# A change to a kernel

A Trainium2 kernel in raw Bass. Each change is traced through the code before it is run; then its result is given, and at the end why.

## The inputs

From the reference program:

~~~python
D_MODEL = 1024
BATCH = 1
SEQ = 1024
DEPTH = 2
GRID_W = 64
CTX_LEN = 256
N_MIXERS = 2
D_INNER = D_MODEL
HEAD_DIM = 64
N_HEADS = D_INNER // HEAD_DIM
N_FGROUPS = 8
FGROUP_DIM = D_INNER // N_FGROUPS
LORA_DECAY = 64
LORA_ICLR = 64
LORA_VRES = 32
N_DIR = 2
N_TSHIFT = 6
N_FOURIER = (DEPTH + 1) // 2
N_RWKV = DEPTH // 2
RMS_EPS = 1e-6
GN_EPS = 64e-5
kernel_name = "fnet_rwkv7_sandwich_adaln_prefix_trunk"
_drawn_inputs = setup_inputs
def setup_inputs(seed: int = 0) -> dict:
    key = jax.random.key(seed)
    ks = iter(jax.random.split(key, 40))
    nrm = lambda shape, s: jax.random.normal(next(ks), shape, jnp.float32) * s
    nv = max(N_RWKV - 1, 0)
    return {
        "x": nrm((BATCH, SEQ, D_MODEL), 1.0),
        "c": nrm((BATCH, D_MODEL), 1.0),
        "ctx": nrm((BATCH, CTX_LEN, D_MODEL), 1.0),
        "c_ctx": nrm((D_MODEL,), 1.0),
        "mod_w": nrm((DEPTH, D_MODEL, 3 * D_MODEL), D_MODEL ** -0.5),
        "mod_b": nrm((DEPTH, 3 * D_MODEL), 0.02),
        "norm_pre": 1.0 + nrm((DEPTH, D_MODEL), 0.05),
        "norm_post": 1.0 + nrm((DEPTH, D_MODEL), 0.05),
        "f_w_in": nrm((N_FOURIER, D_MODEL, 2 * D_INNER), D_MODEL ** -0.5),
        "f_w_mix": nrm((N_FOURIER, N_FGROUPS, FGROUP_DIM, FGROUP_DIM), FGROUP_DIM ** -0.5),
        "f_b_mix": nrm((N_FOURIER, D_INNER), 0.02),
        "f_w_out": nrm((N_FOURIER, D_INNER, D_MODEL), D_INNER ** -0.5),
        "r_mu": jax.random.uniform(next(ks), (N_RWKV, N_TSHIFT, D_MODEL), jnp.float32),
        "r_w_in": nrm((N_RWKV, 4, D_MODEL, D_INNER), D_MODEL ** -0.5),
        "r_w0": jax.random.uniform(next(ks), (N_RWKV, N_DIR, D_INNER), jnp.float32, minval=-3.0, maxval=0.5),
        "r_w1": nrm((N_RWKV, N_DIR, D_MODEL, LORA_DECAY), D_MODEL ** -0.5),
        "r_w2": nrm((N_RWKV, N_DIR, LORA_DECAY, D_INNER), 0.5 * LORA_DECAY ** -0.5),
        "r_a0": nrm((N_RWKV, N_DIR, D_INNER), 0.5),
        "r_a1": nrm((N_RWKV, N_DIR, D_MODEL, LORA_ICLR), D_MODEL ** -0.5),
        "r_a2": nrm((N_RWKV, N_DIR, LORA_ICLR, D_INNER), LORA_ICLR ** -0.5),
        "r_v0": nrm((nv, D_INNER), 0.5),
        "r_v1": nrm((nv, D_MODEL, LORA_VRES), D_MODEL ** -0.5),
        "r_v2": nrm((nv, LORA_VRES, D_INNER), LORA_VRES ** -0.5),
        "r_k_k": 1.0 + nrm((N_RWKV, D_INNER), 0.1),
        "r_k_a": 1.0 + nrm((N_RWKV, D_INNER), 0.1),
        "r_r_k": nrm((N_RWKV, N_HEADS, HEAD_DIM), 0.1),
        "r_ln_w": 1.0 + nrm((N_RWKV, D_INNER), 0.05),
        "r_ln_b": nrm((N_RWKV, D_INNER), 0.01),
        "r_w_out": nrm((N_RWKV, D_INNER, D_MODEL), D_INNER ** -0.5),
    }
def setup_inputs(seed=0):
    import zlib
    import numpy as np
    out = dict(_drawn_inputs(seed))
    spreads = {}
    factors = {'f_b_mix': 3.676, 'r_ln_w': 2.852, 'r_ln_b': 40.768}
    for name, (base, spread) in spreads.items():
        noise = np.random.default_rng([zlib.crc32(name.encode()), seed]).standard_normal(out[name].shape)
        drawn = base * np.exp(spread * noise) if base else spread * noise
        out[name] = __import__('jax').numpy.asarray(drawn.astype(out[name].dtype))
    for name, factor in factors.items():
        out[name] = (out[name] * factor).astype(out[name].dtype)
    return out
~~~

## The kernel

This version passes the check below. Parts that the changes do not touch are left out, as marked.

~~~python
from contextlib import ExitStack
import numpy as np
import concourse.bass as bass
from concourse import mybir
F32 = mybir.dt.float32
I32 = mybir.dt.int32
AX = mybir.AxisListType.X
ALU = mybir.AluOpType
ACT = mybir.ActivationFunctionType
P = 128
D = 1024
KT = D // P
# ... lines 13 to 15 left out
HD = 64
LORA = 64
NDIR = 2
CH = 128
NCH = T // CH
# ... lines 21 to 37 left out
def build(nc, A):
    es = ExitStack()
    with es:
        held = []
        def sem(name):
            held.append(nc.alloc_semaphore(name=name))
            return held[-1]
# ... lines 45 to 57 left out
        v_d = dram("v_token_scratch", [KT * NCH, P, P])
# ... lines 59 to 61 left out
        ps = es.enter_context(nc.psum_tensor("ps", [P, 8, 512], F32))
# ... lines 63 to 66 left out
        ones = es.enter_context(nc.sbuf_tensor("ones", [P, P], F32))
        hones = es.enter_context(nc.sbuf_tensor("hones", [P, P], F32))
        ident = es.enter_context(nc.sbuf_tensor("ident", [P, P], F32))
# ... lines 70 to 108 left out
        with ExitStack() as ph:
            def sb(name, shape):
                return ph.enter_context(nc.sbuf_tensor(name, shape, F32))
# ... lines 112 to 133 left out
            BZ, BX, BY, BCU, BCZ = 0, 1, 2, 7, 5
# ... lines 135 to 161 left out
            with nc.Block() as block:
# ... lines 163 to 382 left out
                def _(pe):
# ... lines 384 to 436 left out
                    def product(g, i):
                        bank = {1: BX, 6: BX, 7: BX, 4: BX, 5: BY, 3: BY, 2: BZ}[i]
# ... lines 439 to 493 left out
        fo = l0.enter_context(nc.sbuf_tensor("k_feats", [P, 3, NDIR, T], F32))
# ... lines 495 to 498 left out
        with ExitStack() as ph:
            def sb(name, shape):
                return ph.enter_context(nc.sbuf_tensor(name, shape, F32))
# ... lines 502 to 508 left out
            rows = nb[0][:].rearrange("p k t -> p (k t)").rearrange("p (b t) -> p b t", b=2)
# ... lines 510 to 517 left out
            cols = lambda t: slice(t * P, t * P + P)
# ... lines 519 to 533 left out
            with nc.Block() as block:
# ... lines 535 to 547 left out
                def _(pe):
# ... lines 549 to 579 left out
                    def turn(n):
                        pe.wait_ge(dg_ready, n + 1)
                        if n >= 2:
                            pe.wait_ge(h_out, (n - 1) * KT)
                        for k in range(KT):
                            mm = pe.matmul(ps[:, hbank(n) + k // 4, k % 4 * P:k % 4 * P + P], xk[:, ORDER[n], k * P:k * P + P], dg[n % 4][:], start=True, stop=True)
                        mm.then_inc(t_mm, 1)
# ... lines 587 to 668 left out
                def _(v):
                    def scaled(n):
# ... lines 671 to 734 left out
        with ExitStack() as ph:
            def sb(name, shape):
                return ph.enter_context(nc.sbuf_tensor(name, shape, F32))
# ... lines 738 to 743 left out
            sa = [unit(3 + 2 * u, 2).rearrange("p (d t) -> p d t", d=NDIR) for u in range(2)]
# ... lines 745 to 750 left out
            four = lambda t: t[:, 0:2048].rearrange("p (k t) -> p k t", k=4)
# ... lines 752 to 771 left out
            BX, BY, BZ = (0, 5), (1, 6), (2, 7)
# ... lines 773 to 793 left out
            with nc.Block() as block:
# ... lines 795 to 906 left out
                def _(pe):
# ... lines 908 to 984 left out
                    def product(q, i):
                        u = q % 2
                        bank = {1: BX, 6: BX, 7: BX, 4: BX, 5: BY, 3: BY, 2: BZ}[i][u]
# ... lines 988 to 1139 left out
                def _(g):
# ... lines 1141 to 1149 left out
                    pairs = lambda t: t.rearrange("p (a b) e -> p a (b e)", b=2)
# ... lines 1151 to 1165 left out
                def _(v):
# ... lines 1167 to 1174 left out
                    def k_tile(j):
                        n = [0]
                        def count(ins):
                            n[0] += 1
                            ins.then_inc(kk_steps, 1)
                        k_ = kn[j % 2]
                        banks = ((ps[:, 3:5, :], pair(k_[:, 0:1024]), pair(fo[:, 2, 0, 0:1024])),
# ... lines 1182 to 1218 left out
                    def add(q, o):
                        u = q % 2
                        last, bank, name = {"11": (2, BZ, "p1"), "12": (3, BY, "u2"), "22": (7, BX, "p5")}[o]
# ... lines 1222 to 1238 left out
                    def mix_gate(lo, b, i):
                        v.wait_ge(p_mm, part_done(NPAIR - 1, i))
                        cols = slice(CTX + 512 * b, CTX + 512 * b + 512)
# ... lines 1242 to 1319 left out
        NL, NH = LAT // P, KT * 2
# ... lines 1321 to 1326 left out
        every = lambda a: a.unsqueeze(2).broadcast_to([P, NH, HD])
# ... lines 1328 to 1348 left out
        first = (load_tile, both_ways, head_sums, centre, squares, square_sums, deviation, inverse, by_deviation)
        scan(nc, es, sem, ps, A, fe_d, v_d, y_d, wl, first, ones, g_st)
        free_semaphores()
        with ExitStack() as ph:
            def sb(name, shape):
                return ph.enter_context(nc.sbuf_tensor(name, shape, F32))
            two = range(2)
            gl, t1 = ([sb(f"{n}{r}", [P] + s) for r in two] for n, s in (("gated", [KT, P]), ("last_scaled_out", [D])))
            x1 = sb("x1", [P, NL, D])
            pd, pb = sb("last_post_diag", [P, KT, P]), sb("last_post_rows", [P, D])
# ... lines 1359 to 1363 left out
            pd_ready, pb_mm, pb_out, o_mm, o_ss, o_root, o_inv, o_used, res, st = (sem(n) for n in (
# ... lines 1365 to 1367 left out
            with nc.Block() as block:
                @block.sync
                def _(sp):
# ... lines 1371 to 1376 left out
                    for n, t in enumerate(ORDER):
                        sp.wait_ge(res, n + 1)
                        sp.dma_start(A["out"][t], x1[:, t]).then_inc(st, 16)
                    sp.wait_ge(st, NL * 16)
                @block.tensor
                def _(pe):
                    def turn(n):
                        if n:
                            pe.wait_ge(normed, n)
                        if n >= 2:
                            pe.wait_ge(turned, (n - 1) * KT)
                        for k in range(KT):
                            mm = pe.transpose(tband(n, k), y[n % 2][:, k * P:k * P + P], ident[:])
                            if k % 4 == 3:
                                mm.then_inc(turn_mm, 1)
# ... lines 1392 to 1412 left out
                def _(act):
# ... lines 1414 to 1436 left out
                    for b in range(2):
                        act.activation(pb[:, b * 512:b * 512 + 512], ps[:, 2 + b, :], ACT.Copy).then_inc(pb_out, 1)
# ... lines 1439 to 1446 left out
                def _(g):
                    post_diag(g, 1, 0, pd[:], pd_ready)
                    for n, t in enumerate(ORDER):
# ... lines 1450 to 1452 left out
                        g.tensor_tensor(x1[:, t], t1[n % 2][:], x1[:, t], ALU.add).then_inc(res, 1)
                @block.vector
                def _(v):
# ... lines 1456 to 1471 left out
                    def gate(n):
                        r = n % 2
                        for i in two:
# ... lines 1475 to 1482 left out
                            v.tensor_tensor(gl[r][:, half], gl[r][:, half], gi[r][:, half], ALU.mult).then_inc(gated, 1)
                    def out(n):
# ... lines 1485 to 1489 left out
                        v.scalar_tensor_tensor(t1[n % 2][:], oband(n), rs[:, n:n + 1], pb[:], ALU.mult, ALU.mult).then_inc(o_used, 1)
# ... lines 1491 to 1500 left out
                            norm(n + 2)
CK = 64
# ... lines 1503 to 1519 stand in the diff
    return j * sum(n) + (full * sum(n) + sum(n[:rest]) + i)
def mirror(cc):
    c = cc % NCH
    return cc - c + (1 - c if c < 2 else NCH + 1 - c)
def scan(nc, es, sem, ps, A, fe_d, v_d, y_d, w_last, first, ones, gate_st):
    load_tile, both_ways, head_sums, centre, squares, square_sums, deviation, inverse, by_deviation = first
    ph = es.enter_context(ExitStack())
    def sb(name, shape, dt=F32):
        return ph.enter_context(nc.sbuf_tensor(name, shape, dt))
    two = range(2)
    B4 = 2 * NDIR
# ... lines 1531 to 1537 stand in the diff
    cum = [sb(f"cum{s}", [P, B4, CK]) for s in two]
# ... lines 1539 to 1553 stand in the diff
        "tile0_in", "tile0_sum", "tile0_means", "tile0_centred", "tile0_sq", "tile0_sq_sum", "tile0_root", "tile0_inv"))
    y1_in, y0_normed = sem("tile1_in"), sem("tile0_normed")
    tab_in, mask_in, decay_ones, mask_ready, msk = sem("scan_tab_in"), sem("mask_in"), sem("decay_ones"), sem("mask_ready"), sem("identities")
    warm = sb("exp_warm", [P, 1])
    ld_f, ld_v, y_st = [sem(f"feat_in{s}") for s in two], [sem(f"v_in{l}") for l in range(SETS)], [sem(f"y_stored{s}") for s in two]
    cum_ready, exp_ready, op_ready, sp_ready = sem("cum_ready"), sem("exp_ready"), sem("operands_ready"), sem("sp_ready")
    pa, pb, pr, psa, pst, py = (sem(n) for n in ("pe_first", "pe_second", "pe_r", "pe_sa", "pe_state", "pe_y"))
    aa, ab, ard, asa, ay = (sem(n) for n in ("act_first", "act_second", "act_r", "act_sa", "act_y"))
    da, db, drm, dst = (sem(n) for n in ("dve_first", "dve_second", "dve_rmask", "dve_state"))
# ... lines 1563 to 1568 stand in the diff
        if v > 0:
            eng.wait_ge(s, v)
    def chunk_done(eng, j, cc):
        if is_lat(cc):
            ge(eng, py, count("y", j, cc, 2))
        else:
# ... lines 1575 to 1584 stand in the diff
        return by_dir.rearrange("p d (i y) -> p d i y", y=2 * k)[:, :, :, 0:k]
    def runs(t, k):
# ... lines 1587 to 1593 stand in the diff
        return decays(cc, rows, 0, 134)[:, :, 0:132].rearrange("p d (b y) -> p d b y", y=66)[:, :, :, 0:CK]
    def upto(cc, rows):
        return decays(cc, rows, 1, 132)[:, :, 0:132].rearrange("p d (b y) -> p d b y", y=66)[:, :, :, 0:CK]
    def pend(cc, rows):
        return decays(cc, rows, 64, 69)[:, :, 0:67:66]
    def pend_turn(c, rows, sub):
        lo, step = (64, 135) if sub == 0 else (130, 3)
        return E1[lng(c)][rows, lo:lo + step + 1:step]
    with nc.Block() as block:
        @block.sync
        def _(sp):
            sp.dma_start(tab[:], A["stab"]).then_inc(tab_in, 16)
            def load_f(j, cc):
# ... lines 1607 to 1609 left out
                sp.dma_start(F[s][:, 640:1152], fe_d[j * NCH + mirror(cc), :, 3:7].rearrange("p f t -> p (f t)")).then_inc(ld_f[s], 16)
                if is_lat(cc):
                    sp.dma_start(F[s][:, 512:640], fe_d[j * NCH + cc, :, 7]).then_inc(ld_f[s], 16)
                    sp.dma_start(F[s][:, 1152:1280], fe_d[j * NCH + mirror(cc), :, 7]).then_inc(ld_f[s], 16)
# ... lines 1614 to 1624 stand in the diff
                for d, cc in ((0, c), (1, mirror(c))):
                    for h in two:
                        a = j * P + h * HD
                        sp.dma_start(y_d[cc - 2, :, d, a:a + HD].rearrange("(b t) v -> t b v", b=2), Y[s][own(h), 2 * d:2 * d + 2, :]).then_inc(y_st[s], 16)
# ... lines 1629 to 1654 left out
        def _(g):
            for l in range(SETS):
                g.memset(E1[l][:], 1.0).then_inc(decay_ones, 1)
# ... lines 1658 to 1688 stand in the diff
                    if c < NCH - 1:
                        state_scaled(j, c, 1)
                if ahead or c + 3 < NCH:
                    operands(j, c + 3)
# ... lines 1693 to 1696 left out
        def _(act):
            act.activation(warm[:], ones[:, 0:1], ACT.Exp)
            act.wait_ge(decay_ones, SETS)
            act.wait_ge(tab_in, 16)
            def identities(s):
                for e in [MT1[s]] + [TT[k][s] for k in LEVELS]:
                    act.activation(e[:], ident.unsqueeze(1).broadcast_to([P, B4, CK]), ACT.Copy).then_inc(msk, 1)
            identities(0)
            def exps(j, cc):
                s, l = par(cc), lng(cc)
                act.wait_ge(cum_ready, count("two", j, cc, 2))
                chunk_done(act, j, cc - SETS)
# ... lines 1709 to 1743 stand in the diff
                    second(j, c + 1, "m4")
                if Q_:
                    r(j, c, 0)
                if ahead or c + 3 < NCH:
# ... lines 1748 to 1772 stand in the diff
                for c in range(0 if j else -3, NCH):
# ... lines 1774 to 1777 left out
            deviation(act, 0).then_inc(y0_root, 1)
# ... lines 1779 to 1786 stand in the diff
                v.wait_ge(mask_ready, 1)
                v.wait_ge(msk, 2 * 6)
            def masked(k, cc, bank):
                lo = 256 + LEVELS.index(k) * 128
                return v.copy_predicated(changed(TT_cols[k][par(cc)], k), runs(mask[:, lo:lo + 128], k), changed(ps[:, bank, :], k))
            def cums(j, cc):
                s = par(cc)
                v.wait_ge(ld_f[s], j * 288 + (cc // NCH * 288 + 32 + cc % NCH // 2 * 64))
                ge(v, exp_ready, count("two", j, cc - 2, 2))
                v.tensor_tensor_scan(flat(cum[s][:, 0:2]), restart, F[s][:, 256:384], 0.0, ALU.mult, ALU.add).then_inc(cum_ready, 1)
# ... lines 1797 to 1841 stand in the diff
                    cums(j, c + 3)
                if j == 0 and c == -2:
# ... lines 1844 to 1876 stand in the diff
                if A_:
# ... lines 1878 to 1895 left out
        def _(pe):
# ... lines 1897 to 1912 stand in the diff
                    for h in two:
                        o = own(h)
                        mm = pe.matmul(out[o, b, :], L[o, b, :], R[o, b, :], start=True, stop=True)
                mm.then_inc(done, 1)
            def t2(j, cc):
# ... lines 1918 to 1924 stand in the diff
                level(lev(4), MT1[s], TT[2][s], pa)
# ... lines 1926 to 2031 stand in the diff
                    m2(j, a)
                if B_:
                    t(j, b, 32)
                if A_:
# ... lines 2036 to 2041 stand in the diff
                    period(j, c, j < KT - 1)
    ph.close()
def kernel(x, c, ctx, c_ctx, mod_w, mod_b, norm_pre, norm_post, f_w_in, f_w_mix, f_b_mix, f_w_out,
# ... lines 2045 to 2049 left out
    cols = lambda a: n(a).reshape(-1, P).T
# ... lines 2051 to 2059 left out
    ct, st = np.cos(tg) / np.sqrt(LAT), np.sin(tg) / np.sqrt(LAT)
    st[0] = np.sin(np.pi * np.arange(HALF + 1) / 2) / np.sqrt(LAT)
    both = lambda a, b: np.stack([a, b], axis=1).reshape(2, P, 2, -1).transpose(1, 0, 2, 3)
# ... lines 2063 to 2074 left out
    first_cols = lambda k, d: [c for c in range(CK) if c // k % 2 == d]
    level_cols = lambda m, k: np.concatenate([m[:, d, first_cols(k, d)] for d in (0, 0, 1, 1)], axis=1)
# ... lines 2077 to 2083 stand in the diff
        "vec": vec,
        "xt": np.ascontiguousarray(np.concatenate([n(ctx)[0], n(x)[0]], axis=0).T.reshape(KT, P, T)),
        "modw": np.ascontiguousarray(n(mod_w).reshape(2, KT, P, 3 * D)),
# ... lines 2087 to 2101 left out
~~~

## The check

Each version is built for the chip and then run in the instruction-level simulator with its race detector on. The run must end, and the outputs must be finite and agree with the reference within bounds. A version can fail by a data race, a semaphore race, a deadlock, NaN or inf, wrong values, a read of memory that it has not written, or a refusal by the build. The simulator fills memory that was never written with NaN and refuses most reads of bytes that still belong to an earlier tile.

## Change 1, to the kernel above

~~~diff
--- before.py
+++ after.py
@@ -1503,17 +1503,18 @@
 LEVELS = (2, 4, 8, 16, 32)
 NMASK = 256 + 128 * len(LEVELS)
 SETS = 5
+REG = {"r": 0, "st": 128, "sa": 256}
 PA = {"g0": 1, "g1": 2, "t2": 3, "m2": 4, "t4": 5}
 PB = {"m4": 1, "t8": 2, "m8": 3, "t16": 4, "m16": 5, "t32": 6, "mt32": 7}
-AA = {"at0": 1, "at1": 2, "bk": 3, "m2": 4}
+AA = {"n0": 1, "n1": 2, "m2": 3}
 AB = {"m4": 1, "m8": 2, "m16": 3, "xt": 4}
-DA = {"ak0": 1, "ak1": 2, "mt1": 3, "m1": 4, "t2": 5, "mt2": 6, "t4": 7}
+DA = {"x0": 1, "x1": 2, "mt1": 3, "m1": 4, "t2": 5, "mt2": 6, "t4": 7}
 DB = {"mt4": 1, "t8": 2, "mt8": 3, "t16": 4, "mt16": 5, "t32": 6}
 LAT_ONLY = lambda n: [0, 0] + [n] * (NCH - 2)
 PER = {"first": [len(PA)] * NCH, "second": [len(PB)] * NCH, "act_first": [len(AA)] * NCH, "act_second": [len(AB)] * NCH,
-       "dve_first": [len(DA)] * NCH, "dve_second": [len(DB)] * NCH, "two": [2] * NCH, "four": [4] * NCH,
-       "operands": [5, 5] + [6] * (NCH - 2), "rmask": LAT_ONLY(1), "y": LAT_ONLY(2),
-       "state": [2] * (NCH - 1) + [1], "scaled": [4] * (NCH - 1) + [2]}
+       "dve_first": [len(DA)] * NCH, "dve_second": [len(DB)] * NCH, "two": [2] * NCH,
+       "operands": [4, 4] + [5] * (NCH - 2), "rmask": LAT_ONLY(2), "y": LAT_ONLY(2),
+       "state": [2] * (NCH - 1) + [1]}
 def count(per, j, cc, i):
     n = PER[per]
     full, rest = divmod(cc, NCH)
@@ -1531,7 +1532,8 @@
     own = lambda h: slice(h * HD, (h + 1) * HD)
     other = lambda h: own(1 - h)
     tab = sb("scan_tab", [P, 576])
-    ident, strict, incl, restart = tab[:, 0:64], tab[:, 64:192], tab[:, 192:448], tab[:, 448:576]
+    ident, restart = tab[:, 0:64], tab[:, 448:576]
+    xmask = [tab[:, 64 + d * 192:256 + d * 192] for d in range(NDIR)]
     maskf = sb("mask_in", [P, NMASK])
     mask = sb("mask", [P, NMASK], I32)
     F = [sb(f"feat{s}", [P, 1792]) for s in two]
@@ -1539,15 +1541,18 @@
     E1 = [sb(f"decay{l}", [P, 272]) for l in range(SETS)]
     E3 = [sb(f"growth{s}", [P, B4, CK]) for s in two]
     bk = [sb(f"bk{s}", [P, B4, 2, CK]) for s in two]
-    ar = [sb(f"ar{l}", [P, B4, 4, CK]) for l in range(SETS)]
-    RBK, BKt, Q, Z = ([sb(f"{n}{l}", [P, 2, B4, CK]) for l in range(SETS)] for n in ("RBK", "BKt", "Q", "Z"))
-    AT, MT1, MT = ([sb(f"{n}{s}", [P, B4, CK]) for s in two] for n in ("AT", "MT1_", "MT"))
+    ar, NG, XG = ([sb(f"{n}{l}", [P, B4, 3, CK]) for l in range(SETS)] for n in ("ar", "NG", "XG"))
+    V = [sb(f"V{l}", [P, B4, CK]) for l in range(SETS)]
+    MT1 = [sb(f"MT1_{s}", [P, B4, CK]) for s in two]
+    MT = [sb(f"MT{q}", [P, B4, CK]) for q in range(3)]
     M_cols = [sb(f"M{s}", [P, B4 * CK + CK]) for s in two]
     TT_cols = {k: [sb(f"TT{k}_{s}", [P, B4 * CK + 2 * k]) for s in two] for k in LEVELS}
     blocks = lambda t: t[:, 0:B4 * CK].rearrange("p (b t) -> p b t", b=B4)
     M, TT = [blocks(t) for t in M_cols], {k: [blocks(t) for t in TT_cols[k]] for k in LEVELS}
     Rs = [sb(f"R{s}", [P, NDIR, CK]) for s in two]
     SP = sb("SP", [P, NDIR, CK])
+    S = [sb(f"S{s}", [P, NDIR, CK]) for s in two]
+    SA = [sb(f"SA{s}", [P, NDIR, CK]) for s in two]
     Y = [sb(f"Y{s}", [P, B4, CK]) for s in two]
     wl_in = sem("w_last_in")
     y0_in, y0_sum, y0_means, y0_centred, y0_sq, y0_sq_sum, y0_root, y0_inv = (sem(n) for n in (
@@ -1563,6 +1568,7 @@
     is_lat = lambda cc: cc % NCH >= 2
     par = lambda cc: cc % 2
     lng = lambda cc: cc % SETS
+    trd = lambda j, cc: (j * NCH + cc) % 3
     flat = lambda t: t.rearrange("p b t -> p (b t)")
     d4 = lambda a: a.rearrange("p (d b) t -> p d b t", d=2)
     def ge(eng, s, v):
@@ -1575,10 +1581,16 @@
             ge(eng, pst, count("state", j, cc, 2))
     def turn(sub, t):
         return t[:, 0:4:3] if sub == 0 else t[:, 1:3]
-    def gp(h, d, b):
-        return ps[:, 2 * h + d, b * 256:(b + 1) * 256].rearrange("p (c t) -> p c t", c=4)
-    def gcol(rows, banks, c):
-        return ps[rows, banks, :].rearrange("p e (b c t) -> p e b c t", b=2, c=4)[:, :, :, c, :]
+    def gp(rows, bank, b, n):
+        return ps[rows, bank, b * 192:b * 192 + n * CK]
+    def gall(bank, c0, c1):
+        return ps[:, bank, 0:384].rearrange("p (b x) -> p b x", b=2)[:, :, c0 * CK:c1 * CK]
+    def gout(t, d, c0, c1):
+        return t.rearrange("p b c t -> p b (c t)")[:, 2 * d:2 * d + 2, c0 * CK:c1 * CK]
+    def chain(sub, name):
+        return ps[:, 6 + sub, REG[name]:REG[name] + 2 * CK].rearrange("p (d t) -> p d t", d=2)
+    def ybank(sub):
+        return ps[:, 2 + sub, 0:2 * CK].rearrange("p (d t) -> p d t", d=2)
     lev = lambda bank: ps[:, bank, 0:256].rearrange("p (b t) -> p b t", b=B4)
     def changed(t, k):
         by_dir = t[:, 0:B4 * CK + 2 * k].rearrange("p (d x) -> p d x", d=2)[:, :, 0:2 * CK]
@@ -1587,7 +1599,6 @@
         return t.rearrange("p (d i x) -> p d i x", d=2, x=k)
     def x_cols(t):
         return t.rearrange("p b (h x) -> p (b h) x", h=2)[:, 1:7].rearrange("p (d h) x -> p d h x", d=2)[:, :, 0:3:2]
-    seq = lambda bank: ps[:, bank, 0:128].rearrange("p (d t) -> p d t", d=2)
     def decays(cc, rows, lo, ds):
         return E1[lng(cc)][rows, lo:lo + 2 * ds].rearrange("p (d x) -> p d x", d=2)
     def before(cc, rows):
@@ -1614,11 +1625,10 @@
             def load_v(j, cc):
                 l = lng(cc)
                 chunk_done(sp, j, cc - SETS)
-                for t in (Q, Z):
-                    for h in two:
-                        for d, c in ((0, cc), (1, mirror(cc))):
-                            sp.dma_start(t[l][other(h), h, 2 * d:2 * d + 2, :],
-                                         v_d[j * NCH + c, :, h * HD:(h + 1) * HD].rearrange("(b s) i -> s b i", b=2)).then_inc(ld_v[l], 16)
+                for h in two:
+                    for d, c in ((0, cc), (1, mirror(cc))):
+                        sp.dma_start(V[l][other(h), 2 * d:2 * d + 2, :],
+                                     v_d[j * NCH + c, :, h * HD:(h + 1) * HD].rearrange("(b s) i -> s b i", b=2)).then_inc(ld_v[l], 16)
             def store_y(j, c):
                 s = par(c)
                 sp.wait_ge(ay, count("y", j, c, 2))
@@ -1658,31 +1668,22 @@
             g.wait_ge(tab_in, 16)
             def state_scaled(j, c, sub):
                 l = lng(c)
-                g.wait_ge(dst, count("four", j, c, 2 * sub) + 2)
-                for h in two:
-                    if h == 1 and sub == 0:
-                        g.wait_ge(op_ready, count("operands", j, c + 3, 0) if j < KT - 1 else min(count("operands", j, c + 3, 0), count("operands", KT, 0, 0)))
-                    g.tensor_tensor(SP[own(h)], turn(sub, Q[l][own(h), h]),
-                                    pend_turn(c, own(h), sub).unsqueeze(2).broadcast_to([HD, NDIR, CK]),
-                                    ALU.mult).then_inc(sp_ready, 1)
+                g.wait_ge(dst, count("two", j, c, sub) + 1)
+                g.tensor_tensor(SP[:], S[sub][:], pend_turn(c, slice(0, P), sub).unsqueeze(2).broadcast_to([P, NDIR, CK]), ALU.mult).then_inc(sp_ready, 1)
             def operands(j, cc):
                 s, l = par(cc), lng(cc)
                 every = slice(0, P)
                 fe = lambda rows, lo, x: F[s][rows, lo:lo + 2 * x].rearrange("p (d x) -> p d x", d=2)[:, :, 0:P].rearrange("p d (b t) -> p d b t", b=2)
                 g.wait_ge(exp_ready, count("two", j, cc, 2))
-                if j or cc >= 3:
-                    g.wait_ge(sp_ready, count("scaled", j, cc - 3, 4 if cc % NCH != 2 else 2))
                 ge(g, pa, count("first", j, cc - 2, PA["g1"]))
                 for slot, lo in ((0, 128), (1, 0)):
                     g.tensor_tensor(d4(bk[s][:, :, slot, :]), fe(every, lo, 768), d4(E3[s][:]), ALU.mult).then_inc(op_ready, 1)
                 chunk_done(g, j, cc - SETS)
-                for d in range(NDIR):
-                    g.tensor_tensor(ar[l][:, 2 * d:2 * d + 2, 0::3, :], fe(every, 384, 256)[:, d].unsqueeze(2).broadcast_to([P, 2, 2, CK]),
-                                    before(cc, every)[:, d].unsqueeze(2).broadcast_to([P, 2, 2, CK]), ALU.mult).then_inc(op_ready, 1)
-                g.tensor_tensor(d4(ar[l][:, :, 2, :]), d4(ident.unsqueeze(1).broadcast_to([P, B4, CK])),
+                g.tensor_tensor(d4(ar[l][:, :, 0, :]), fe(every, 384, 256), before(cc, every), ALU.mult).then_inc(op_ready, 1)
+                g.tensor_tensor(d4(ar[l][:, :, 1, :]), d4(ident.unsqueeze(1).broadcast_to([P, B4, CK])),
                                 pend(cc, every).unsqueeze(3).broadcast_to([P, 2, 2, CK]), ALU.mult).then_inc(op_ready, 1)
                 if is_lat(cc):
-                    g.tensor_tensor(d4(ar[l][:, :, 1, :]), fe(every, 512, 640), upto(cc, every), ALU.mult).then_inc(op_ready, 1)
+                    g.tensor_tensor(d4(ar[l][:, :, 2, :]), fe(every, 512, 640), upto(cc, every), ALU.mult).then_inc(op_ready, 1)
             def period(j, c, ahead):
                 if c >= 0:
                     state_scaled(j, c, 0)
@@ -1709,35 +1710,30 @@
                 act.activation(E1[l][:, 0:264].rearrange("p (b y) -> p b y", y=66)[:, :, 1:CK + 1], cum[s][:], ACT.Exp, scale=-DECAY).then_inc(exp_ready, 1)
                 ge(act, op_ready, count("operands", j, cc - 2, 2))
                 act.activation(E3[s][:], cum[s][:], ACT.Exp, scale=DECAY).then_inc(exp_ready, 1)
-            def first_at(j, cc):
-                act.wait_ge(pa, count("first", j, cc, PA["g1"]))
-                for h in two:
-                    act.activation(d4(AT[par(cc)][own(h)]), gcol(own(h), slice(2 * h, 2 * h + 2), 3 * h), ACT.Copy).then_inc(aa, 1)
-            def first_bk(j, cc):
-                act.wait_ge(da, count("dve_first", j, cc, DA["ak1"]))
-                act.activation(BKt[lng(cc)][:].rearrange("p h (d b) t -> p (h d) b t", b=2), gcol(slice(0, P), slice(0, 4), 2), ACT.Copy).then_inc(aa, 1)
+            def first_n(j, cc, d):
+                act.wait_ge(pa, count("first", j, cc, PA[f"g{d}"]))
+                act.activation(gout(NG[lng(cc)], d, 0, 2), gall(0, 0, 2), ACT.Copy).then_inc(aa, 1)
             def first_m2(j, cc):
                 act.wait_ge(pa, count("first", j, cc, PA["m2"]))
                 act.activation(changed(M_cols[par(cc)], 2), changed(ps[:, 4, :], 2), ACT.Copy).then_inc(aa, 1)
             def second(j, cc, name):
                 act.wait_ge(pb, count("second", j, cc, PB["mt32" if name == "xt" else name]))
                 if name == "xt":
-                    act.activation(x_cols(MT[par(cc)]), x_cols(lev(5)), ACT.Copy).then_inc(ab, 1)
+                    act.activation(x_cols(MT[trd(j, cc)]), x_cols(lev(5)), ACT.Copy).then_inc(ab, 1)
                 else:
                     k = int(name[1:])
                     act.activation(changed(M_cols[par(cc)], k), changed(ps[:, 5, :], k), ACT.Copy).then_inc(ab, 1)
             def r(j, c, sub):
                 act.wait_ge(pr, count("two", j, c, sub + 1))
-                act.activation(Rs[sub][:], seq(6), ACT.Copy).then_inc(ard, 1)
+                act.activation(Rs[sub][:], chain(sub, "r"), ACT.Copy).then_inc(ard, 1)
             def sa(j, c, sub):
                 act.wait_ge(psa, count("two", j, c, sub + 1))
-                for h in two:
-                    act.activation(turn(sub, Z[lng(c)][own(h), h]), seq(7)[own(h)], ACT.Copy).then_inc(asa, 1)
+                act.activation(SA[sub][:], chain(sub, "sa"), ACT.Copy).then_inc(asa, 1)
             def y(j, c, sub):
                 if sub == 0:
                     ge(act, y_st[par(c)], j * 256 + (c - 2) // 2 * 64)
                 act.wait_ge(py, count("y", j, c, sub + 1))
-                act.activation(turn(sub, Y[par(c)]), seq(7), ACT.Copy).then_inc(ay, 1)
+                act.activation(turn(sub, Y[par(c)]), ybank(sub), ACT.Copy).then_inc(ay, 1)
             def period(j, c, ahead):
                 A_, B_, Q_ = c + 2 >= 0 and (ahead or c + 2 < NCH), c + 1 >= 0 and (ahead or c + 1 < NCH), c >= 0
                 if B_:
@@ -1748,25 +1744,26 @@
                     exps(j, c + 3)
                 if j == 0 and c == -2:
                     identities(1)
+                if A_:
+                    first_n(j, c + 2, 0)
                 if Q_:
                     sa(j, c, 0)
-                if A_:
-                    first_at(j, c + 2)
                 if B_:
                     second(j, c + 1, "m8")
                 if A_:
-                    first_bk(j, c + 2)
+                    first_n(j, c + 2, 1)
                 if Q_ and is_lat(c):
                     y(j, c, 0)
                 if Q_:
                     r(j, c, 1)
-                    sa(j, c, 1)
                 if B_:
                     second(j, c + 1, "m16")
+                if Q_:
+                    sa(j, c, 1)
+                if A_:
+                    first_m2(j, c + 2)
                 if Q_ and is_lat(c):
                     y(j, c, 1)
-                if A_:
-                    first_m2(j, c + 2)
                 if B_:
                     second(j, c + 1, "xt")
             for j in range(KT):
@@ -1779,8 +1776,7 @@
         @block.vector
         def _(v):
             v.wait_ge(tab_in, 16)
-            for h in two:
-                v.memset(turn(0, Q[0][own(h), h]), 0.0).then_inc(dst, 1)
+            v.memset(S[0][:], 0.0).then_inc(dst, 1)
             def masks():
                 v.wait_ge(mask_in, 16)
                 v.tensor_copy(mask[:], maskf[:]).then_inc(mask_ready, 1)
@@ -1797,45 +1793,38 @@
                 v.tensor_tensor_scan(flat(cum[s][:, 2:4])[:, ::-1], restart, F[s][:, 1024:1152][:, ::-1], 0.0, ALU.mult, ALU.add).then_inc(cum_ready, 1)
             def first_mt1(j, cc):
                 s = par(cc)
-                v.wait_ge(aa, count("act_first", j, cc, AA["at1"]))
-                v.copy_predicated(flat(MT1[s][:]), mask[:, 0:256], flat(AT[s][:])).then_inc(da, 1)
+                v.wait_ge(aa, count("act_first", j, cc, AA["n1"]))
+                v.copy_predicated(MT1[s][:], mask[:, 0:256].rearrange("p (b t) -> p b t", b=B4), NG[lng(cc)][:, :, 0, :]).then_inc(da, 1)
             def first_m1(j, cc):
                 s = par(cc)
                 v.wait_ge(da, count("dve_first", j, cc, DA["mt1"]))
                 v.transpose(flat(M[s]), flat(MT1[s][:])).then_inc(da, 1)
-            def first_ak(j, cc):
-                l = lng(cc)
-                v.wait_ge(pa, count("first", j, cc, PA["g1"]))
-                for h in two:
-                    o = other(h)
-                    v.tensor_tensor(d4(ar[l][o, :, 3 * h, :]), gcol(o, slice(2 * h, 2 * h + 2), 3 * h),
-                                    strict[o].rearrange("p (d t) -> p d t", d=2).unsqueeze(2).broadcast_to([HD, 2, 2, CK]), ALU.mult).then_inc(da, 1)
-            def first_r(j, cc):
-                v.wait_ge(aa, count("act_first", j, cc, AA["bk"]))
-                v.tensor_tensor(RBK[lng(cc)][:].rearrange("p h (d b) t -> p (h d) b t", b=2), gcol(slice(0, P), slice(0, 4), 1),
-                                incl.rearrange("p (e t) -> p e t", e=4).unsqueeze(2).broadcast_to([P, 4, 2, CK]), ALU.mult).then_inc(drm, 1)
+            def first_x(j, cc, d):
+                n = 3 if is_lat(cc) else 2
+                v.wait_ge(pa, count("first", j, cc, PA[f"g{d}"]))
+                v.tensor_tensor(gout(XG[lng(cc)], d, 0, n), gall(1, 0, n), xmask[d][:, 0:n * CK].unsqueeze(1).broadcast_to([P, 2, n * CK]), ALU.mult).then_inc(da, 1)
+            def first_r(j, cc, d):
+                v.wait_ge(aa, count("act_first", j, cc, AA[f"n{d}"]))
+                v.tensor_tensor(gout(NG[lng(cc)], d, 2, 3), gall(0, 2, 3), xmask[d][:, 128:192].unsqueeze(1).broadcast_to([P, 2, CK]), ALU.mult).then_inc(drm, 1)
             def first_t(j, cc, k):
                 v.wait_ge(pa, count("first", j, cc, PA[f"t{k}"]))
                 masked(k, cc, 4).then_inc(da, 1)
             def first_mt2(j, cc):
                 v.wait_ge(aa, count("act_first", j, cc, AA["m2"]))
-                v.transpose(flat(MT[par(cc)][:]), flat(M[par(cc)])).then_inc(da, 1)
+                v.transpose(flat(MT[trd(j, cc)][:]), flat(M[par(cc)])).then_inc(da, 1)
             def second_t(j, cc, k):
                 v.wait_ge(pb, count("second", j, cc, PB[f"t{k}"]))
                 masked(k, cc, 5).then_inc(db, 1)
             def second_mt(j, cc, k):
                 v.wait_ge(ab, count("act_second", j, cc, AB[f"m{k}"]))
-                v.transpose(flat(MT[par(cc)][:]), flat(M[par(cc)])).then_inc(db, 1)
+                v.transpose(flat(MT[trd(j, cc)][:]), flat(M[par(cc)])).then_inc(db, 1)
             def state(j, c, sub):
-                l = lng(c + sub)
                 if c == NCH - 1 and sub == 1:
-                    for h in two:
-                        v.memset(turn(0, Q[l][own(h), h]), 0.0).then_inc(dst, 1)
+                    v.memset(S[0][:], 0.0).then_inc(dst, 1)
                     return
-                v.wait_ge(sp_ready, count("scaled", j, c, 2 * sub + 2))
+                v.wait_ge(sp_ready, count("state", j, c, sub + 1))
                 v.wait_ge(pst, count("state", j, c, sub + 1))
-                for h in two:
-                    v.tensor_tensor(turn(1 - sub, Q[l][own(h), h]), seq(6)[own(h)], SP[own(h)], ALU.add).then_inc(dst, 1)
+                v.tensor_tensor(S[1 - sub][:], chain(sub, "st"), SP[:], ALU.add).then_inc(dst, 1)
             def period(j, c, ahead):
                 A_, B_, Q_ = c + 2 >= 0 and (ahead or c + 2 < NCH), c + 1 >= 0 and (ahead or c + 1 < NCH), c >= 0
                 if ahead or c + 3 < NCH:
@@ -1844,33 +1833,31 @@
                     masks()
                 if B_:
                     second_mt(j, c + 1, 4)
+                if A_:
+                    first_x(j, c + 2, 0)
+                    if is_lat(c + 2):
+                        first_r(j, c + 2, 0)
+                if B_:
                     second_t(j, c + 1, 8)
-                lat = Q_ and is_lat(c)
-                if A_:
-                    first_ak(j, c + 2)
-                    if not lat:
-                        first_mt1(j, c + 2)
                 if Q_:
                     state(j, c, 0)
-                if lat and B_:
+                if B_:
                     second_mt(j, c + 1, 8)
                 if A_:
-                    if lat:
-                        first_mt1(j, c + 2)
+                    first_x(j, c + 2, 1)
+                    first_mt1(j, c + 2)
                     first_m1(j, c + 2)
                 if B_:
-                    if not lat:
-                        second_mt(j, c + 1, 8)
                     second_t(j, c + 1, 16)
                 if A_:
+                    if is_lat(c + 2):
+                        first_r(j, c + 2, 1)
                     first_t(j, c + 2, 2)
+                if Q_:
+                    state(j, c, 1)
                 if B_:
                     second_mt(j, c + 1, 16)
-                if Q_:
-                    state(j, c, 1)
                 if A_:
-                    if is_lat(c + 2):
-                        first_r(j, c + 2)
                     first_mt2(j, c + 2)
                 if B_:
                     second_t(j, c + 1, 32)
@@ -1897,16 +1884,24 @@
             pairs = [(d, h) for d in range(NDIR) for h in two]
             def products(j, cc, d):
                 s, l = par(cc), lng(cc)
+                n = 3 if is_lat(cc) else 2
                 if d == 0:
                     pe.wait_ge(op_ready, count("operands", j, cc + 1, 0))
-                    ge(pe, aa, count("act_first", j, cc - 1, AA["bk"]))
-                    ge(pe, da, count("dve_first", j, cc - 1, DA["ak1"]))
+                    ge(pe, aa, count("act_first", j, cc - 1, AA["n1"]))
+                    ge(pe, da, count("dve_first", j, cc - 1, DA["x1"]))
                     ge(pe, drm, count("rmask", j, cc, 0))
-                cols = [slice(h, h + 3) if is_lat(cc) else slice(2 * h, 3 + h, 2 - h) for h in two]
+                else:
+                    pe.wait_ge(aa, count("act_first", j, cc, AA["n0"]))
+                    pe.wait_ge(da, count("dve_first", j, cc, DA["x0"]))
+                    ge(pe, drm, count("rmask", j, cc, 1 if is_lat(cc) else 0))
                 for b in two:
+                    i = 2 * d + b
                     for h in two:
                         o = own(h)
-                        mm = pe.matmul(gp(h, d, b)[:, cols[h], :], bk[s][o, 2 * d + b, :, :], ar[l][o, 2 * d + b, cols[h], :], start=True, stop=True)
+                        pe.matmul(gp(o, 0, b, n), bk[s][o, i, h, :], ar[l][o, i, 0:n, :], start=True, stop=True)
+                    for h in two:
+                        o = own(h)
+                        mm = pe.matmul(gp(other(h), 1, b, n), bk[s][o, i, 1 - h, :], ar[l][o, i, 0:n, :], start=True, stop=True)
                 mm.then_inc(pa, 1)
             def level(out, L, R, done):
                 for b in range(B4):
@@ -1918,7 +1913,7 @@
                 s = par(cc)
                 pe.wait_ge(da, count("dve_first", j, cc, DA["m1"]))
                 ge(pe, da, count("dve_first", j, cc - 1, DA["t4"]))
-                level(lev(4), AT[s], M[s], pa)
+                level(lev(4), NG[lng(cc)][:, :, 0, :], M[s], pa)
             def m2(j, cc):
                 s = par(cc)
                 pe.wait_ge(da, count("dve_first", j, cc, DA["t2"]))
@@ -1926,106 +1921,146 @@
             def t4(j, cc):
                 s = par(cc)
                 pe.wait_ge(aa, count("act_first", j, cc, AA["m2"]))
-                level(lev(4), AT[s], M[s], pa)
+                level(lev(4), NG[lng(cc)][:, :, 0, :], M[s], pa)
             def m4(j, cc):
                 s = par(cc)
                 pe.wait_ge(da, count("dve_first", j, cc, DA["t4"]))
                 ge(pe, ab, count("act_second", j, cc - 1, AB["xt"]))
-                level(lev(5), MT[s], TT[4][s], pb)
+                level(lev(5), MT[trd(j, cc)], TT[4][s], pb)
             def t(j, cc, k):
                 s = par(cc)
                 pe.wait_ge(ab, count("act_second", j, cc, AB[f"m{k // 2}"]))
-                level(lev(5), AT[s], M[s], pb)
+                level(lev(5), NG[lng(cc)][:, :, 0, :], M[s], pb)
             def m(j, cc, k):
                 s = par(cc)
                 pe.wait_ge(db, count("dve_second", j, cc, DB[f"t{k}"]))
-                level(lev(5), MT[s], TT[k][s], pb)
+                level(lev(5), MT[trd(j, cc)], TT[k][s], pb)
             def mt32(j, cc):
                 s = par(cc)
                 pe.wait_ge(db, count("dve_second", j, cc, DB["t32"]))
-                level(lev(5), TT[32][s], MT[s], pb)
+                level(lev(5), TT[32][s], MT[trd(j, cc)], pb)
             def at(sub, d):
                 return 2 * d + (sub if d == 0 else 1 - sub)
-            def r(j, c, sub):
-                l = lng(c)
-                pe.wait_ge(dst, count("four", j, c, 2 * sub) + 2)
+            def following(j, c, sub):
                 if sub == 0:
-                    pe.wait_ge(ld_v[l], j * 256 + 128 + c // SETS * 128)
-                    pe.wait_ge(da, count("dve_first", j, c, DA["ak1"]))
-                for d, h in pairs:
-                    mm = pe.matmul(seq(6)[own(h), d, :], ar[l][:, at(sub, d), 3 * h, :], Q[l][:, h, at(sub, d), :], start=True, stop=True)
+                    return (c, 1)
+                return (c + 1, 0) if j < KT - 1 or c + 1 < NCH else None
+            def v_of_a(j, nx, d):
+                c, sub = nx
+                i = at(sub, d)
+                for h in two:
+                    pe.matmul(chain(sub, "r")[own(h), d, :], XG[lng(c)][other(h), i, 0, :], V[lng(c)][other(h), i, :], start=d == 0, stop=False, skip_group_check=True)
+            def v_of_k(j, nx, d):
+                c, sub = nx
+                i = at(sub, d)
+                for h in two:
+                    pe.matmul(chain(sub, "st")[own(h), d, :], XG[lng(c)][other(h), i, 1, :], V[lng(c)][other(h), i, :], start=False, stop=False, skip_group_check=True)
+            def v_of_r(j, nx, d):
+                c, sub = nx
+                i = at(sub, d)
+                for h in two:
+                    pe.matmul(ybank(sub)[own(h), d, :], XG[lng(c)][other(h), i, 2, :], V[lng(c)][other(h), i, :], start=d == 0, stop=False, skip_group_check=True)
+            def v_ready(j, cc):
+                pe.wait_ge(ld_v[lng(cc)], j * 128 + (cc // NCH * 128 + 64 + cc % NCH // SETS * 64))
+                pe.wait_ge(da, count("dve_first", j, cc, DA["x1"]))
+            def has_state(nx):
+                return nx != (NCH - 1, 1)
+            def v_alone(j, nx):
+                v_ready(j, nx[0])
+                for d in range(NDIR):
+                    v_of_a(j, nx, d)
+                for d in range(NDIR):
+                    v_of_k(j, nx, d)
+                if is_lat(nx[0]):
+                    for d in range(NDIR):
+                        v_of_r(j, nx, d)
+            def a_state(j, c, sub):
+                nx = following(j, c, sub)
+                pe.wait_ge(dst, count("two", j, c, sub) + 1)
+                if nx and nx[1] == 0:
+                    v_ready(j, nx[0])
+                for d in range(NDIR):
+                    for h in two:
+                        o = own(h)
+                        mm = pe.matmul(chain(sub, "r")[o, d, :], ar[lng(c)][o, at(sub, d), 0, :], S[sub][o, d, :], start=False, stop=True, skip_group_check=True)
+                    if nx:
+                        v_of_a(j, nx, d)
                 mm.then_inc(pr, 1)
+            def r_state(j, c, sub):
+                nx = following(j, c, sub)
+                for d in range(NDIR):
+                    if is_lat(c):
+                        for h in two:
+                            o = own(h)
+                            pe.matmul(ybank(sub)[o, d, :], ar[lng(c)][o, at(sub, d), 2, :], S[sub][o, d, :], start=False, stop=False, skip_group_check=True)
+                    if nx and has_state(nx):
+                        v_of_k(j, nx, d)
             def sa(j, c, sub):
+                nx = following(j, c, sub)
                 pe.wait_ge(ard, count("two", j, c, sub + 1))
                 if sub == 0:
                     pe.wait_ge(ab, count("act_second", j, c, AB["xt"]))
-                ge(pe, ay, count("y", j, c, sub if is_lat(c) else 0))
+                ride = nx and is_lat(nx[0])
+                if ride:
+                    ge(pe, ay, count("y", j, nx[0] - 1, sub + 1 if is_lat(nx[0] - 1) else 0) if sub else count("y", j, c - 1, 2 if is_lat(c - 1) else 0))
+                for d in range(NDIR):
+                    for h in two:
+                        o = own(h)
+                        mm = pe.matmul(chain(sub, "sa")[o, d, :], MT[trd(j, c)][o, at(sub, d), :], Rs[sub][o, d, :], start=False, stop=True, skip_group_check=True)
+                    if ride:
+                        v_of_r(j, nx, d)
+                mm.then_inc(psa, 1)
+            def b_state(j, c, sub):
+                pe.wait_ge(asa, count("two", j, c, sub + 1))
+                if not has_state((c, sub)):
+                    return
                 for d, h in pairs:
                     o = own(h)
-                    mm = pe.matmul(seq(7)[o, d, :], MT[par(c)][o, at(sub, d), :], Rs[sub][o, d, :], start=True, stop=True)
-                mm.then_inc(psa, 1)
-            def state(j, c, sub):
-                l = lng(c)
-                if sub == 0 or not is_lat(c):
-                    pe.wait_ge(asa, count("four", j, c, 2 * sub + 2))
-                if c == NCH - 1 and sub == 1:
-                    return
-                for d, h in pairs:
-                    mm = pe.matmul(seq(6)[own(h), d, :], BKt[l][:, h, at(sub, d), :], Z[l][:, h, at(sub, d), :], start=True, stop=True)
+                    mm = pe.matmul(chain(sub, "st")[o, d, :], NG[lng(c)][o, at(sub, d), 1, :], SA[sub][o, d, :], start=False, stop=True, skip_group_check=True)
                 mm.then_inc(pst, 1)
-            def y_state(j, c, sub):
-                l = lng(c)
-                pe.wait_ge(asa, count("four", j, c, 2 * sub + 2))
+            def y(j, c, sub):
                 if sub == 0:
-                    pe.wait_ge(drm, count("rmask", j, c, 1))
+                    pe.wait_ge(drm, count("rmask", j, c, 2))
                 for d, h in pairs:
                     o = own(h)
-                    pe.matmul(seq(7)[o, d, :], ar[l][o, at(sub, d), 1, :], Q[l][o, h, at(sub, d), :], start=d == 0, stop=False, skip_group_check=True)
-            def y(j, c, sub):
-                l = lng(c)
-                for d, h in pairs:
-                    mm = pe.matmul(seq(7)[own(h), d, :], RBK[l][:, h, at(sub, d), :], Z[l][:, h, at(sub, d), :], start=False, stop=True, skip_group_check=True)
+                    mm = pe.matmul(ybank(sub)[o, d, :], NG[lng(c)][o, at(sub, d), 2, :], SA[sub][o, d, :], start=False, stop=True, skip_group_check=True)
                 mm.then_inc(py, 1)
             def period(j, c, ahead):
                 A_, B_, Q_ = c + 2 >= 0 and (ahead or c + 2 < NCH), c + 1 >= 0 and (ahead or c + 1 < NCH), c >= 0
                 a, b = c + 2, c + 1
                 lat = Q_ and is_lat(c)
                 if Q_:
-                    r(j, c, 0)
+                    a_state(j, c, 0)
+                    r_state(j, c, 0)
                 if B_:
                     m4(j, b)
                 if A_:
                     products(j, a, 0)
+                if Q_:
+                    sa(j, c, 0)
                 if B_:
                     t(j, b, 8)
                 if Q_:
-                    sa(j, c, 0)
+                    b_state(j, c, 0)
+                if lat:
+                    y(j, c, 0)
+                if B_:
+                    m(j, b, 8)
                 if A_:
                     products(j, a, 1)
-                if B_:
-                    m(j, b, 8)
                 if Q_:
-                    state(j, c, 0)
-                if lat:
-                    y_state(j, c, 0)
-                    y(j, c, 0)
-                    r(j, c, 1)
+                    a_state(j, c, 1)
+                    r_state(j, c, 1)
                 if B_:
                     t(j, b, 16)
-                if lat:
+                if Q_:
                     sa(j, c, 1)
-                elif Q_:
-                    r(j, c, 1)
                 if A_:
                     t2(j, a)
-                if Q_ and not lat:
-                    sa(j, c, 1)
                 if B_:
                     m(j, b, 16)
-                if lat:
-                    y_state(j, c, 1)
                 if Q_:
-                    state(j, c, 1)
+                    b_state(j, c, 1)
                 if lat:
                     y(j, c, 1)
                 if A_:
@@ -2036,6 +2071,8 @@
                     t4(j, a)
                 if B_:
                     mt32(j, b)
+                if j == 0 and c == -1:
+                    v_alone(j, (0, 0))
             pe.wait_ge(tab_in, 16)
             for j in range(KT):
                 for c in range(0 if j else -2, NCH):
@@ -2077,7 +2114,8 @@
     smask = np.concatenate([np.repeat(tab_levels[0], 2, axis=1).reshape(P, 256)] + [level_cols(m, k) for m, k in zip(tab_levels[1:], LEVELS)], axis=1)
     strict, incl = dirs(s < t, s > t), dirs(s <= t, s >= t)
     restart = np.tile(np.arange(P) % CK != 0, (P, 1))
-    stab = np.concatenate([s == t, strict.reshape(P, 128), np.tile(incl.reshape(P, 128), (1, 2)), restart], axis=1)
+    xcols = [m for d in range(NDIR) for m in (strict[:, d], np.ones((P, CK)), incl[:, d])]
+    stab = np.concatenate([s == t] + xcols + [restart], axis=1)
     up = lambda w: n(w).reshape(NDIR * LORA, KT, P).transpose(1, 0, 2)
     down = lambda w: np.ascontiguousarray(n(w).reshape(NDIR, KT, P, LORA).transpose(2, 1, 0, 3).reshape(P, KT, P))
     arrays = {
~~~

### Trace

1. The hunks, in order.
- `REG` is new, and `AA`, `DA` and `PER` are renamed or recounted. "operands" becomes 4 or 5 per chunk, "rmask" 2, and "four" and "scaled" go.
- `xmask` takes the place of `strict` and `incl` in `tab[:, 64:448]`.
- `ar` has 3 columns. `NG`, `XG`, `V`, `S` and `SA` are new, `MT` has three slots, and `AT`, `RBK`, `BKt`, `Q` and `Z` go.
- `trd` is new. `gp` and `gall` use banks 0 and 1, `chain` banks 6 and 7, `ybank` banks 2 and 3.
- SP loads `V` with 4 DMAs per chunk.
- GpSimd: `state_scaled` is one instruction, and `operands` is rewritten.
- ACT: `first_n`, `r`, `sa` and `y` are rewritten, and `period` reordered.
- DVE: `first_x`, `first_r` and `state` are rewritten, and `period` reordered.
- PE: products, the chain, y and the period order are rewritten; `v_alone` is added.
- Host: `stab` is rebuilt.

2. Tables. `stab` is 64 + 2·192 + 128 = 576 columns, which equals `tab`. `xmask[d]` holds strict, ones, incl, matching the new `ar` order a, pend, r. With T = 1280, NCH = 10.

In `bk[s][o, i, h, :]`, is slot h the right one for head 1? The old code put slot 0 in rows 0–63 and slot 1 in rows 64–127, and read AT from `own(h)`, so slot h was already head h's. `NG` sits on own rows and `XG` on other rows, beside `V[l][other(h)]`. Closed.

3. Space. Per set the old buffers took 4096 + 4·2048 = 12288 bytes. The new ones take 3·3072 + 1024 = 10240. With five sets the total shrinks, and the added `S`, `SA` and third `MT` are about 2 KiB in place of two `AT`. Closed.

4. Counters.
- `da` order on DVE is x0, x1, mt1, m1, t2, mt2, t4, as `DA` says.
- `aa` order is n0, n1, m2.
- `op_ready` increments are 2 + 1 + 1, plus 1 for a latent chunk: 4 or 5.
- `dst` starts at 1 from `v.memset(S[0][:], 0.0)`, so `count("two", j, c, sub) + 1` is 1 at (0,0), 2 at (0,1) and 20 at (9,1). The closing memset makes it 21 for j = 1.
- `ld_v` gets 64 per chunk and two chunks per set per j, as `j * 128 + ... + 64` expects.

These agree.

5. Banks 0 and 1. Can `products(j, cc, 1)` overwrite d = 0 too early? It waits for `AA["n0"]`, `DA["x0"]` and, on a latent chunk, one more rmask. The next chunk's d = 0 waits for n1, x1 and every earlier rmask. ACT and DVE both read bank 0, but `first_r` waits for `AA[f"n{d}"]`, so the reads do not overlap. The Trainium skill says overlapping reads collide too; this wait separates them.

6. Banks 6 and 7. r and st then overwrite first and add later, and sa only overwrites, the behaviour the Trainium skill gives for PSUM.

What was in `chain(1 - sub)` when `a_state` clears it? Its st was read by the `state` whose `dst` is waited for. Its r was read before `ard`, and its sa before `asa`, both already waited for by the previous half. The first fill is `v_alone(j, (0, 0))` at c = -1; chunk 0's x1 comes from period -2. Closed.

7. `S`, `SP` and `MT`. `state` waits for `sp_ready` and `pst`. `SP` is rewritten only after `dst` of the state that read it. The three `MT` slots are reused by chunk c+2 after chunk c-1, whose matmuls precede c+2's `m2` on PE. Closed.

8. The y banks. `v_of_r` for the next half rides inside `sa`, preceded by:
`ge(pe, ay, count("y", j, nx[0] - 1, sub + 1 if is_lat(nx[0] - 1) else 0) if sub else count("y", j, c - 1, 2 if is_lat(c - 1) else 0))`.

- sub = 0: nx = (c, 1), bank 3, last used by (c-1, 1). The wait is for both y of c-1. At c = 2 it is 0 and skipped, and at c = 3 it is 2. Right.
- sub = 1, c = 1: nx = (2, 0), nx[0]-1 = 1 is not latent, so the value is 0 at j = 0 and skipped.
- sub = 1, c = 2: nx = (3, 0), bank 2, last used by (2, 0). Only the first y of chunk 2 is needed, `ay` = 1. The code takes `sub + 1` = 2: `count("y", 0, 2, 2)` = 0 + 0 + 2 = 2.

Can `ay` reach 2 there? It rises only in ACT `y`, once per half. The second increment comes from `y(0, 2, 1)`, which first does `act.wait_ge(py, count("y", j, c, sub + 1))`, that is `py` ≥ 2. `py` is raised only by PE's `y`, and the second time by `y(j, c, 1)` of chunk 2.

9. Is that PE `y` ahead of the wait? PE's period runs `sa(j, c, 1)`, then `t2`, `m(j, b, 16)`, `b_state(j, c, 1)`, and only then `y(j, c, 1)`. PE's stream waits in order, so `y(0, 2, 1)` lies behind a wait that needs its own result. PE waits for ACT's `ay`, and ACT waits for PE's `py`.

Could the conditional parse otherwise? The inner `count(...)` closes after `else 0`, and the outer `if sub else` picks between two complete counts. For sub = 1 the first is taken, so i is 2. `count` adds `i` as given. `ge` skips only values that are not positive, and 2 is positive.

10. Does ACT stop even sooner? Its `sa(j, c, 1)` stands before `y(j, c, 1)` and waits for `psa`, which PE raises only after the blocked wait. So ACT stops there, and the cycle is the same. DVE `first_t(0, 4, 2)`, which stands before `state(0, 2, 1)`, waits for a `pa` that PE's `t2` raises behind the blocked wait, and GpSimd and SP follow. Nothing else raises `ay`.

11. Operand forms. `gp(o, 0, b, n)` is a flat [64, n·64] output against `ar[l][o, i, 0:n, :]`, with the same element count and inside one bank (384 columns at most). The Trainium skill does not give a rule that matching element counts in different groupings are refused. GpSimd's new operands are all in SBUF, and each DVE product takes one PSUM input.

12. Weighing. No race or unwritten read turned up in the periods before chunk 2, and builder refusal of the flat output is a small residue. The wait in `sa(0, 2, 1)` for `ay` ≥ 2 cannot be met on any schedule, since one y has been evacuated and the other is queued behind it. The version should hang at j = 0, c = 2, second half.

Verdict before the run: it deadlocks (chance of passing: 3 in 100).

### Result

The version failed with a data race.

~~~text
PsumBankConflict: PSUM bank conflict (core 0): PE WRITE(ps) and the earlier PE WRITE(ps) both use PSUM bank 6, partitions 0-31, and nothing orders them: the earlier instruction is PE instruction #1955 and engine PE is only synchronized with PE instructions through #1932. PSUM collision: two Tensor Engine matmuls from different row tiles (stationary operands at SBUF partitions 64 and 0, tiling mode 64x64) write the same PSUM bank quadrant (partitions 0-63 and 0-63) without ordering. The PE array runs different row tiles of one tiling mode concurrently; on trn2 this is NRT error 1004 (PSUM_COLLISION) at 4 or more fp32 columns per matmul and silently wrong sums at 1-2 columns.
Prior Instruction I-13226 :  PE Matmult out=[dt.float32@ps_set+3264:[[4096, 64], [1, 64]]] in=[dt.float32@V0_set+16576:[[256, 64], [1, 64]], dt.float32@XG0_set+49792:[[768, 64], [1, 64]]] start_tensor_calc=False stop_tensor_calc=False tile_size=(64, 64) tile_position=(64, 0) 
Current Instruction I-13229 :  PE Matmult wait:S[dve_state]>=1 out=[dt.float32@ps_set+3072:[[4096, 64], [1, 64]]] in=[dt.float32@S0_set:[[128, 64], [1, 64]], dt.float32@ar0_set:[[768, 64], [1, 64]]] start_tensor_calc=False stop_tensor_calc=True tile_size=(64, 64) tile_position=(0, 0) 
~~~

## Trying a fix

The prior matmul reads `XG0` and `V0` at partitions 64-127, row tile 64, and writes column 192 of bank 6: `v_of_k` for d = 1 from `v_alone(j, (0, 0))`. The current one is `a_state(0, 0, 0)`, row tile 0, same quadrants. Its wait, `dve_state` >= 1, is met by the first memset of `S[0]` and orders no matmul. Step 6 weighed only bits and reads. Later halves are ordered by `pst` through `dst`; at the turn of j the `asa` wait in `b_state` does it. Only the first fill added by the change lacks an order. Putting it before `mt32` and waiting for that level's `pb` supplies one without another semaphore. The wait of steps 8 and 9 must also go: half 1 needs only the first y, count 1.

~~~diff
--- before.py
+++ after.py
@@ -2003,5 +2003,5 @@
                 ride = nx and is_lat(nx[0])
                 if ride:
-                    ge(pe, ay, count("y", j, nx[0] - 1, sub + 1 if is_lat(nx[0] - 1) else 0) if sub else count("y", j, c - 1, 2 if is_lat(c - 1) else 0))
+                    ge(pe, ay, count("y", j, nx[0] - 1, 1 if is_lat(nx[0] - 1) else 0) if sub else count("y", j, c - 1, 2 if is_lat(c - 1) else 0))
                 for d in range(NDIR):
                     for h in two:
@@ -2070,8 +2070,10 @@
                 if A_:
                     t4(j, a)
+                if j == 0 and c == -1:
+                    v_alone(j, (0, 0))
                 if B_:
                     mt32(j, b)
                 if j == 0 and c == -1:
-                    v_alone(j, (0, 0))
+                    pe.wait_ge(pb, count("second", j, b, PB["mt32"]))
             pe.wait_ge(tab_in, 16)
             for j in range(KT):
~~~

Matmuls complete in issue order, so `pb` = 7 after `mt32(0, 0)` places all of `v_alone` before `a_state`. The fill now precedes `mt32`, safe if the left-out SP loads of `V` need nothing from that level, which is likely. `ay` = 1 comes from a y issued earlier, so the cycle opens. Left-out code that uses banks beside the scan, and later halves never yet run, are the main risk. Chance of passing: 72 in 100.

The patched version passed the check.

The pass confirms the two edits together: no race or deadlock remains under the check. It does not test either hunk alone, and the patched version was not run on a chip. The `pb` wait cures the race, since it is met only once `mt32(0, 0)`, issued after the fill, has completed. The order is wider than the race needs: `a_state(0, 0, 0)` waits for `mt32(0, 0)` too, and that level stands behind the arrival of chunk 0's `V`.

## Why change 1 failed

The rule is on the Trainium skill's PSUM page: matmuls from different row tiles of one tiling mode must not write one bank quadrant at the same time, and software has to order them; queue order is not enough. Before the change, the `r` and `state` products in bank 6 each contracted over all 128 partitions, so no two row tiles met there.

A chip would be harmed: the skill gives error 1004 for such writes at 4 or more columns; these have 64.

The trace in hindsight. Step 6 closed banks 6 and 7 by asking only who had read the old contents, and ended on `v_alone`: "The first fill is `v_alone(j, (0, 0))` at c = -1 ... Closed." PE order was taken as enough, although step 4 had already noted that `dst` starts at 1 from the memset. Step 12's "No race" before chunk 2 is false.

The deadlock of steps 8 to 10 appears real on the code: `ay` >= 2 stands before PE's `y(0, 2, 1)`. No run shows it, because the race stopped the first run earlier and the patched version, which asks for 1 there, mended both at once. Step 10 names the wrong place for ACT to stop: `second(j, c + 1, "m16")` stands before ACT's `sa(j, c, 1)` and waits for a `pb` that PE's `m(j, b, 16)` raises, and that product is already behind the blocked wait. The cycle is there all the same.

Step 3 undercounted: `S`, `SA` and the third `MT` total 3072 bytes, not about 2 KiB. The total still shrinks.

To carry over. When matmuls from different row tiles of one tiling mode write one PSUM bank quadrant, at the same columns or at others, list each product's row tile and find a semaphore path or an explicit drain from each one's completion to the next different tile. Check first fills and loop boundaries separately, where a memset's increment may meet the wait.
